# A change to a kernel

A Trainium2 kernel in raw Bass. Each change is traced through the code before it is run; then its result is given, and at the end why.

## The inputs

From the reference program:

~~~python
D_MODEL = 1024
BATCH = 1
SEQ = 512
DEPTH = 1
DSA_PATTERNS = ((128, 1), (512, 4), (2048, 16))
DSA_GROUPS = 3
DSA_HEADS = 8
DSA_HEAD_DIM = 64
DSA_WIDTH = DSA_HEADS * DSA_HEAD_DIM
DSA_BLOCK = 128
ROPE_THETA = 10000.0
GDN_HEADS = 8
GDN_KEY_DIM = 64
GDN_VAL_DIM = 64
GDN_K_WIDTH = GDN_HEADS * GDN_KEY_DIM
GDN_V_WIDTH = GDN_HEADS * GDN_VAL_DIM
GDN_CONV = 4
GDN_CHUNK = 64
NORM_EPS = 1e-6
IN_SIZES = (
    DSA_GROUPS * 3 * DSA_WIDTH,
    DSA_WIDTH,
    2 * GDN_K_WIDTH + GDN_V_WIDTH,
    GDN_V_WIDTH,
    GDN_HEADS,
    GDN_HEADS,
    D_MODEL,
    D_MODEL,
)
IN_WIDTH = sum(IN_SIZES)
GRID_W = 64
CTX_LEN = 256
HEAD_DIM = D_MODEL // 16
A_HEADS = 4
B_HEADS = 4
C_HEADS = 8
A_WIDTH = A_HEADS * HEAD_DIM
B_WIDTH = B_HEADS * HEAD_DIM
C_WIDTH = C_HEADS * HEAD_DIM
MIX_WIDTH = A_WIDTH + B_WIDTH + C_WIDTH
HGRN_CHUNK = 16
HGRN_F_FLOOR = 1e-20
RWKV_W_RANK = 64
RWKV_A_RANK = 64
RWKV_G_RANK = 128
RWKV_LN_EPS = 64e-5
NA_WIN_ROWS = 8
NA_WIN_COLS = 16
def setup_inputs(seed=0):
    out = dict(first_inputs(seed))
    for name, value in second_inputs(seed + 1).items():
        if name != "x":
            out[name + "_2"] = value
    return out
def setup_inputs(seed=0):
    import zlib
    import numpy as np
    out = dict(_drawn_inputs(seed))
    spreads = {}
    factors = {'gdn_norm_w': 3.034,
     'ctx_2': 13.748,
     'norm1_gain_2': 8.0,
     'norm2_gain_2': 37.808,
     'b_ada_2': 2.973,
     'hgrn_gn_gain_2': 64.0,
     'rwkv_w_up_2': 30.384,
     'rwkv_a0_2': 8.0,
     'rwkv_kk_scale_2': 200.0,
     'rwkv_k_a_2': 8.0,
     'rwkv_ln_gain_2': 200.0,
     'rwkv_ln_bias_2': 200.0,
     'na_q_gain_2': 64.0,
     'na_k_gain_2': 64.0,
     'na_rpb_2': 200.0,
     'b_router_group_2': 64.0,
     'b_router_expert_2': 64.0,
     'c_ctx_2': 6.438,
     'rwkv_w0_2': 8.0}
    for name, (base, spread) in spreads.items():
        noise = np.random.default_rng([zlib.crc32(name.encode()), seed]).standard_normal(out[name].shape)
        drawn = base * np.exp(spread * noise) if base else spread * noise
        out[name] = jnp.asarray(drawn.astype(out[name].dtype))
    for name, factor in factors.items():
        out[name] = (out[name] * factor).astype(out[name].dtype)
    return out
~~~

## The kernel

This version passes the check below. Parts that the changes do not touch are left out, as marked.

~~~python
import math
from contextlib import ExitStack
import numpy as np
import concourse.bass as bass
from concourse import mybir
F32 = mybir.dt.float32
ALU = mybir.AluOpType
ACT = mybir.ActivationFunctionType
AX = mybir.AxisListType
P = 128
S = 512
CTX = 256
T2 = CTX + S
D = 1024
KD = D // P
TT = S // P
TC = T2 // P
CT = CTX // P
HD = 64
# ... lines 20 to 34 left out
        self.eng, self.sem, self.n = eng, sem, 0
# ... lines 36 to 41 left out
    turn = 0
# ... lines 43 to 54 left out
        s.sem = dict(zip(names, self.handles))
# ... lines 56 to 64 left out
class Program:
    def __init__(self, sems, **engines):
        self.sems, self.engines = list(sems), engines
def in_turn(*parts, over=None, start=0.0):
    total = over or start + sum(share for share, prog in parts)
    spans, at = [], start
# ... lines 71 to 91 left out
    total = sum(share for share, prog in parts)
    spans, at = [], 0.0
# ... lines 94 to 108 left out
        self.ring, self.tiles, self.at, self.extra = ring, tiles, 0, None
        self.slot = [g % (self.N + 1) if g < wider else (g - wider) % self.N for g in range(len(tiles))]
        self.before = [max((b for b in range(g) if self.slot[b] == self.slot[g]), default=None) for g in range(len(tiles))]
# ... lines 112 to 114 left out
    def take(self, n):
        self.at += n
        return self.at - n
# ... lines 118 to 139 left out
    def __init__(self, nc, K, at, source, folds, banks, plain=0, ready=None):
        self.nc, self.K, self.at, self.source, self.folds, self.banks, self.plain, self.ready = nc, K, at, source, folds, banks, plain, ready
# ... lines 142 to 148 left out
    def halve(eng, ns, sem, x, y, done=0):
# ... lines 150 to 189 left out
    def multiply(self, eng, sem, q, halved=(0, 0, 0, 0)):
# ... lines 191 to 221 left out
        product("X", own(0, 0), plain(0, 0), True).then_inc(sem["prod"], 1)
# ... lines 223 to 234 left out
        product("X", sums(1), diffs(1), False).then_inc(sem["prod"], 1)
# ... lines 236 to 241 left out
        product("X", sums(2), diffs(2), False).then_inc(sem["prod"], 1)
# ... lines 243 to 250 left out
        at, prod = self.at(q), 5 * self.before(q)
# ... lines 252 to 254 left out
        at, prod, copied = self.at(q), 5 * self.before(q), self.copies(q)
# ... lines 256 to 258 left out
    def copy(self, eng, sem, q, i, raw, shape=None, unit=1):
# ... lines 260 to 265 left out
        to, ps = raw(tile)[:, cols.start // unit:cols.stop // unit], shape(ps) if shape else ps
        self.nc.scalar.activation(to, ps, ACT.Copy).then_inc(sem["copied"], 1)
    def add(self, eng, sem, q, i, raw, shape=None, unit=1):
# ... lines 269 to 271 left out
        to, ps = raw(tile)[:, cols.start // unit:cols.stop // unit], shape(ps) if shape else ps
# ... lines 273 to 291 left out
        at, i, g = min(waiting)
        waiting.remove((at, i, g))
        after = next(g, None)
# ... lines 295 to 320 left out
    def __init__(self, outs, func=ACT.Copy):
        self.outs, self.func = outs, func
def projection(nc, K, h, tiles, banks, emptied=None, free=None, by_vector=False):
    n, first, ws = len(tiles), K.stream.take(len(tiles)), K.stream
    def place(t, out):
        bank, at, width = out[0], out[1], out[2]
# ... lines 327 to 376 left out
def feature_tile(to, ctx=True):
    outs = [(1, 0, CTX, part_of(0, CTX), True, to[:, 0:CTX].unsqueeze(1), CTX)] if ctx else []
    return Tile(outs + [(0, 0, S, part_of(CTX, S), True, to[:, -S:].unsqueeze(1), S)])
def token_tile(to, ctx=True):
# ... lines 381 to 388 left out
                sync.dma_start(to, of).then_inc(st.sem["loaded"], 16)
            sync.wait_ge(st.sem["loaded"], 16 * len(pairs))
def first_norm(nc, K, x, h, cos, sin, scratch, pieces, consts, late, sums):
    n = len(pieces)
    rate, acc, square = scratch[:, 0], scratch[:, 1], scratch[:, 2:4]
# ... lines 394 to 397 left out
        for i, (to, of) in enumerate(pieces):
# ... lines 399 to 402 left out
        for to, of in ((cos, consts["cos1"]), (sin, consts["sin1"])):
# ... lines 404 to 406 left out
        for to, of in late:
            eng.dma_start(to, of).then_inc(sem["late"], 16)
        yield 1.0
        eng.wait_ge(sem["late"], 16 * len(late))
# ... lines 411 to 418 left out
            nc.scalar.activation(acc if k == 0 else square[:, k % 2], x[:, k], ACT.Square).then_inc(sem["squared"], 1)
        eng.wait_ge(sem["vecs"], 16)
        eng.wait_ge(sem["summed"], 1)
        nc.scalar.activation(rate, K.psum[:, sums], ACT.Ln, scale=1.0 / D, bias=K.eps).then_inc(sem["rooted"], 1)
        eng.wait_ge(sem["rooted"], 1)
        nc.scalar.activation(rate, rate, ACT.Exp, scale=-0.5).then_inc(sem["rooted"], 1)
    def tensor(eng, sem):
        yield 1.5 / 24 * 168 / 281
        eng.wait_ge(sem["const"], 16)
        eng.wait_ge(sem["added"], KD - 1)
        nc.tensor.matmul(K.psum[:, sums], K.ones, acc, start=True, stop=True).then_inc(sem["summed"], 1)
# ... lines 430 to 433 left out
            eng.wait_ge(sem["squared"], k + 1)
# ... lines 435 to 440 left out
        eng.wait_ge(sem["rooted"], 2)
# ... lines 442 to 451 left out
    nc.scalar.activation(rstd, K.psum[:, bank, :n_tok], ACT.Ln, scale=1.0 / D, bias=K.eps).then_inc(sem["rooted"], 1)
    eng.wait_ge(sem["rooted"], done + 1)
    nc.scalar.activation(rstd, rstd, ACT.Exp, scale=-0.5).then_inc(sem["rooted"], 1)
# ... lines 455 to 462 left out
                eng.wait_ge(sem["loaded"], 16)
            if k >= 2:
                eng.wait_ge(sem["used"], k - 1)
            nc.scalar.activation(square[:, k % 2], ctx[:, k], ACT.Square).then_inc(sem["squared"], 1)
# ... lines 467 to 469 left out
    def tensor(eng, sem):
        for k in range(KD):
            yield 0.32 + 0.03 * k
            eng.wait_ge(sem["squared"], k + 1)
            nc.tensor.matmul(K.psum[:, bank, :CTX], K.ones, square[:, k % 2], start=(k == 0), stop=(k == KD - 1)).then_inc(sem["used"], 1)
    def vector(eng, sem):
        link = Chain(eng, sem["v"])
# ... lines 477 to 479 left out
                eng.wait_ge(sem["loaded"], 16)
                eng.wait_ge(sem["rooted"], 2)
            link(nc.vector.scalar_tensor_tensor(out(k), ctx[:, k], gain[:, k:k + 1], K.rstd[:, 1, :CTX], ALU.mult, ALU.mult))
            nc.vector.tensor_scalar(out(k), out(k), shift[:, k:k + 1], None, ALU.add)
    return Program(["loaded", "squared", "used", "rooted", "v"], sync=sync, scalar=scalar, tensor=tensor, vector=vector)
# ... lines 485 to 488 left out
        nc.scalar.activation(r1, K.psum[:, sums[0]], ACT.Ln, scale=1.0 / D, bias=K.eps).then_inc(sem["rooted"], 1)
        eng.wait_ge(sem["rooted"], 1)
        nc.scalar.activation(r1, r1, ACT.Exp, scale=-0.5).then_inc(sem["rooted"], 1)
        eng.wait_ge(sem["scaled"], 1)
        nc.scalar.activation(r12, r12, ACT.Ln, scale=1.0 / D, bias=K.eps).then_inc(sem["rooted"], 1)
        eng.wait_ge(sem["rooted"], 3)
        nc.scalar.activation(r12, r12, ACT.Exp, scale=-0.5).then_inc(sem["rooted"], 1)
        for k in range(KD):
            eng.wait_ge(sem["scaled"], k + 3)
            nc.scalar.activation(out(k), out(k), ACT.Identity, bias=shift[:, k:k + 1]).then_inc(K.h2_ready, 1)
    def vector(eng, sem):
        link = Chain(eng, sem["v"])
        yield 0.0
        link(nc.vector.tensor_tensor(both, gain, gain2, ALU.mult))
        eng.wait_ge(sem["rooted"], 2)
        link(nc.vector.tensor_tensor(r12, r1, r1, ALU.mult))
        nc.vector.tensor_tensor(r12, r12, K.psum[:, sums[1]], ALU.mult).then_inc(sem["scaled"], 1)
        eng.wait_ge(sem["rooted"], 4)
        nc.vector.tensor_tensor(r12, r12, r1, ALU.mult).then_inc(sem["scaled"], 1)
        eng.wait_ge(sem["scaled"], 2)
        for k in range(KD):
            nc.vector.scalar_tensor_tensor(out(k), x[:, k], both[:, k:k + 1], r12, ALU.mult, ALU.mult).then_inc(sem["scaled"], 1)
# ... lines 511 to 516 left out
    bank = lambda g: (0, 2, 3, 5)[g % NB]
# ... lines 518 to 523 left out
        eng.wait_ge(sem["turned"], len(groups))
        weights.request(eng, 2 * weights.EARLY)
    def gpsimd(eng, sem):
        yield 0.0
        nc.gpsimd.tensor_scalar(count1, K.count, 1.0, None, ALU.add)
# ... lines 529 to 541 left out
            m.then_inc(sem["turned"], 1)
# ... lines 543 to 545 left out
            eng.wait_ge(sem["turned"], g + 1)
# ... lines 547 to 552 left out
    return Program(["turned", "copied"], sync=sync, gpsimd=gpsimd, tensor=tensor, scalar=scalar)
# ... lines 554 to 558 left out
    def gpsimd(eng, sem):
        yield 0.0
        eng.wait_ge(K.weighted, KD)
        halving, folding = two.halve(eng, nc.gpsimd, sem, h, diffs), two.fold(eng, nc.gpsimd, sem, two.plain)
        for step in (halving, folding, halving, folding, folding, folding, halving, halving):
            next(step)
        for q in range(two.plain + 1, n):
            yield q / n
            for _ in two.fold(eng, nc.gpsimd, sem, q):
                pass
    def tensor(eng, sem):
        for q in range(n):
            for at in two.multiply(eng, sem, q, (1, 2, 3, 4)):
                yield (q + at) / n
# ... lines 573 to 603 left out
            nc.vector.tensor_tensor(to, of, by, ALU.mult).then_inc(sem["turned"], 1)
# ... lines 605 to 627 left out
    def gpsimd(eng, sem):
        yield n / (n + nz)
        eng.wait_ge(K.normed, KD)
        eng.wait_ge(ws.used, first)
        for _ in two.halve(eng, nc.gpsimd, sem, h, diffs):
            pass
        for q in range(nz // 2):
            for _ in two.fold(eng, nc.gpsimd, sem, q):
                pass
# ... lines 637 to 688 left out
    def tensor(eng, sem):
        for t, x in enumerate(tiles):
            yield t / nt
            if t >= nb:
                eng.wait_ge(sem["read"], t - nb + 1)
            nc.tensor.matmul(K.psum[:, banks[t % nb], :n], K.rot, x, start=True, stop=True).then_inc(sem["rotated"], 1)
# ... lines 695 to 871 left out
            def turn(u):
                pe.wait_ge(sem["exped"], 2 * u + 2)
                if u >= 2:
                    copied(pe, u - 2)
                for par in range(2):
                    for j in range(keys(u)):
                        at = (2 * par + j) * P
                        ins = nc.tensor.transpose(K.psum[:, 4 + u % 2, at:at + P], s_sb[:, u % 3, par, j * P:(j + 1) * P], K.ident[:])
                ins.then_inc(sem["turned"], 1)
# ... lines 881 to 1011 left out
def first_block(nc, K, a, x1):
    top = ExitStack()
    def sb(name, shape, stack=top):
        return stack.enter_context(nc.sbuf_tensor(name, shape, F32))
# ... lines 1016 to 1019 left out
    def hold(name, shape):
        return held.enter_context(nc.sbuf_tensor(name, shape, F32, side="right"))
# ... lines 1022 to 1048 left out
    def sb(name, shape):
        return nc.alloc_sbuf_tensor(name, shape, F32, side="right")
    K.vecs2, K.rows2, K.reset = sb("vecs2", [P, N_VECS2]), sb("rows2", [P, 768]), sb("reset", [P, T2])
    at = 0
    def take(n):
        nonlocal at
        at += n
        return K.vecs2[:, at - n:at]
# ... lines 1057 to 1065 left out
ADA_GROUPS, ADA_PARTS, ADA_SLOTS = 3, 4, 4
# ... lines 1067 to 1100 left out
def merge_stage(nc, K, a, h, x1, spare, gatedB, merged):
    ph = ExitStack()
    def sb(name, shape):
        return ph.enter_context(nc.sbuf_tensor(name, shape, F32))
# ... lines 1105 to 1116 left out
    with Stage(nc, "merge", "gated", "taken", "v", *two.SEMS, *[f"ada{j}" for j in range(ADA_SLOTS)],
# ... lines 1118 to 1140 left out
        def _(pe):
# ... lines 1142 to 1154 left out
            def turn(g):
                pe.wait_ge(sem["adapted"], g + 1)
                if g >= 1:
                    pe.wait_ge(sem["modded"], g)
                for q in range(4):
                    m = nc.tensor.transpose(K.psum[:, banks + 1, q * P:(q + 1) * P], out[:, g % 2, q * P:(q + 1) * P], K.ident[:])
                m.then_inc(sem["turned"], 1)
# ... lines 1162 to 1170 left out
        def _(act):
# ... lines 1172 to 1174 left out
            def gate(q, i):
                two.whole(act, sem, q, i)
                nc.scalar.activation(raw(q)(i), raw(q)(i), ACT.Sigmoid).then_inc(sem["gated"], 1)
# ... lines 1178 to 1199 left out
        def _(dve):
            link = Chain(dve, sem["v"])
            def modulate(g):
                dve.wait_ge(sem["turned"], g + 1)
                ps = K.psum[:, banks + 1].rearrange("p (q j w) -> p q j w", q=4, w=32)[:, :, :, 0:2]
                bias = K.b_ada[:, 16 * g:16 * g + 16].rearrange("p (j q) -> p q j", q=4)
# ... lines 1206 to 1229 left out
def out_project(nc, K, src, x, gain, banks, sums, buffers, diffs, folds):
    n, ws = KD // 2, K.stream
    first, acc, square = ws.take(KD), buffers[:, 0:2], buffers[:, 2:4]
    two = Pairs(nc, K, lambda q: first + 2 * q, lambda q: (src, diffs), folds, banks, plain=1)
    def gpsimd(eng, sem):
        for q in range(n):
            yield q / n
            for _ in two.fold(eng, nc.gpsimd, sem, q):
                pass
    def tensor(eng, sem):
        for q in range(n):
            for at in two.multiply(eng, sem, q, (1, 2, 3, 4)):
                yield (q + at) / n
        eng.wait_ge(sem["summed"], 2 * (KD - 2))
        for i in range(2):
            nc.tensor.matmul(K.psum[:, sums[i]], K.ones, acc[:, i], start=True, stop=False)
        for i in range(2):
            eng.wait_ge(sem["squared"], 2 * (KD - 1) + i + 1)
            nc.tensor.matmul(K.psum[:, sums[i]], K.ones, square[:, i], start=False, stop=True)
    def vector(eng, sem):
        def total(t, which=(0, 1)):
# ... lines 1251 to 1292 left out
    def scalar(eng, sem):
        for t in range(KD):
            yield (t // 2 + (0.65 + 0.5 * (t % 2) if t < 2 else 0.93 + 0.13 * (t % 2))) / n
            two.whole(eng, sem, t // 2, t % 2)
            for i in range(2):
                if t >= 2:
                    eng.wait_ge(sem["summed"], 2 * (t - 2) + i + 1)
                to = acc[:, i] if t == 0 else square[:, i]
                nc.scalar.activation(to, x[:, t], ACT.Square, scale=gain[:, t:t + 1] if i else 1.0).then_inc(sem["squared"], 1)
    return Program(["squared", "summed"] + two.SEMS, sync=ws.requests(first, KD), gpsimd=gpsimd, tensor=tensor, vector=vector, scalar=scalar)
def early_project(nc, K, a, ring, mix_h, mix_n, x, gain, tiles, banks):
    src = [mix_h[:, 0], mix_h[:, 1]] + [mix_n[:, k] for k in range(4)]
    n = len(tiles)
    def sync(eng, sem):
        for i, t in enumerate(tiles):
# ... lines 1308 to 1310 left out
            eng.dma_start(ring[:, i % 2, 0:2], a["wo2"][t][:, 0:2]).then_inc(sem[f"w{i % 2}"], 16)
            eng.dma_start(ring[:, i % 2, 2:6], a["wo2"][t][:, 4:8]).then_inc(sem[f"w{i % 2}"], 16)
    def tensor(eng, sem):
        for i, t in enumerate(tiles):
            for k in range(6):
                if k % 2 == 0:
                    yield 0.1 + 0.88 * (i + k / 6) / n
                if k == 0:
                    eng.wait_ge(sem[f"w{i % 2}"], 32 * (i // 2 + 1))
                    if i >= 2:
                        eng.wait_ge(sem["taken"], i - 1)
                m = nc.tensor.matmul(K.psum[:, banks[i % 2]], ring[:, i % 2, k], src[k], start=(k == 0), stop=(k == 5))
            m.then_inc(sem["done"], 1)
    def vector(eng, sem):
        for i, t in enumerate(tiles):
            yield min(1.0, 0.1 + 0.88 * (i + 1.1) / n)
            eng.wait_ge(sem["done"], i + 1)
            nc.vector.scalar_tensor_tensor(x[:, t], K.psum[:, banks[i % 2]], gain[:, t:t + 1], x[:, t], ALU.mult, ALU.add).then_inc(sem["taken"], 1)
    return Program(["w0", "w1", "done", "taken"], sync=sync, tensor=tensor, vector=vector)
class Logits:
    def __init__(self, nc, stack, gain, shift):
# ... lines 1332 to 1334 left out
        self.gained = small[:, KD * N_LOGITS:n].rearrange("p (k n) -> p k n", k=KD)
        self.base, self.br = small[:, n:n + N_LOGITS], small[:, n + N_LOGITS:n + 2 * N_LOGITS]
        n += 2 * N_LOGITS
        self.last = small[:, n:n + N_LOGITS + 1]
        n += N_LOGITS + 1
        self.rate, self.std = small[:, n:n + TT], small[:, n + TT:n + 2 * TT]
        self.gain, self.shift = gain, shift
# ... lines 1342 to 1375 stand in the diff
        eng.wait_ge(sem["added"], KD - 2)
        nc.tensor.matmul(K.psum[:n_lg, LOGITS], pre.last, acc, start=False, stop=False)
        eng.wait_ge(sem["squared"], KD)
        nc.tensor.matmul(K.psum[:n_lg, LOGITS], pre.last, K.tmp[:, (KD - 1) % 2], start=False, stop=True).then_inc(sem["logits"], 1)
        eng.wait_ge(sem["lifted"], 1)
        for t in range(TT):
            m = nc.tensor.transpose(K.psum[:, BACK, t * n_lg:(t + 1) * n_lg], raw[:, t * P:(t + 1) * P], K.ident[:n_lg, :n_lg])
        m.then_inc(sem["back"], 1)
    def gpsimd(eng, sem):
        yield 0.0
        nc.gpsimd.memset(pre.gained, 0.0).then_inc(sem["gained"], 1)
        nc.gpsimd.memset(pre.last, 0.0).then_inc(sem["zeroed"], 1)
        eng.wait_ge(sem["zeroed"], 1)
        nc.gpsimd.memset(pre.last[:, N_LOGITS:], 1.0).then_inc(sem["gained"], 1)
        eng.wait_ge(sem["small"], 16 * len(loads))
        eng.wait_ge(sem["gained"], 1)
        nc.gpsimd.tensor_tensor(pre.gained[:, :, :N_LOGITS], pre.wr, over_heads(pre.gain, N_LOGITS), ALU.mult).then_inc(sem["gained"], 1)
    def vector(eng, sem):
        def add(t):
            eng.wait_ge(sem["squared"], t + 1)
            if t >= 2:
                eng.wait_ge(sem["added"], t - 1)
            nc.vector.tensor_tensor(acc, acc, K.tmp[:, t % 2], ALU.add).then_inc(sem["added"], 1)
        yield 1.0
        for t in range(KD):
            eng.wait_ge(sem["done"], t + 1)
# ... lines 1402 to 1408 stand in the diff
        yield 1.0
        for t in range(KD):
            eng.wait_ge(sem["taken"], t + 1)
            if t >= 3:
                eng.wait_ge(sem["added"], t - 2)
            nc.scalar.activation(acc if t == 0 else K.tmp[:, t % 2], x[:, t], ACT.Square).then_inc(sem["squared"], 1)
        eng.wait_ge(sem["logits"], 1)
        nc.scalar.activation(raw, K.psum[:n_lg, LOGITS], ACT.Copy).then_inc(sem["lifted"], 1)
        eng.wait_ge(sem["back"], 1)
        nc.scalar.activation(pre.rate, K.psum[:, BACK, 0:TT * n_lg].rearrange("p (t n) -> p t n", n=n_lg)[:, :, N_LOGITS], ACT.Ln,
                             scale=1.0 / D, bias=K.eps).then_inc(sem["rooted"], 1)
# ... lines 1420 to 1423 left out
def over_heads(ap, n=HD):
    shape = list(ap.shape) + [n]
    return ap.unsqueeze(len(ap.shape)).broadcast_to(shape)
def over_rows(ap, n):
    return ap.unsqueeze(1).broadcast_to([ap.shape[0], n] + list(ap.shape[1:]))
def beats(nc, K, bank, n):
    for i in range(n):
        nc.tensor.matmul(K.psum[:, bank, 0:P], K.ident, K.ones, start=True, stop=True)
# ... lines 1432 to 1434 left out
SEED, FIRST_LEVEL, PRELUDE = 8, 3, 0.4
def invert(nc, K, at, xt, n_batch, early, work, lanes, banks, seeds, seed_banks, apart):
    btw, xw, yw = work
    late = HD - early
# ... lines 1439 to 1459 left out
    total, pre = len(steps), PRELUDE
# ... lines 1461 to 1478 left out
    def tensor(eng, sem):
# ... lines 1480 to 1505 left out
        def spread(g):
            eng.wait_ge(sem["packed"], g + 1)
            for i, r in enumerate(rows):
                m = nc.tensor.matmul(row(g, i), seeds.rep[:, r], of_group(seeds.own, g), start=True, stop=True)
            m.then_inc(sem["spread"], 1)
# ... lines 1511 to 1551 left out
    def vector(eng, sem):
# ... lines 1553 to 1568 left out
        def begin(s):
# ... lines 1570 to 1573 left out
            wide = lambda x: x.rearrange("p i (g c) -> p i g c", c=SEED)
# ... lines 1575 to 1668 left out
    def tensor(eng, sem):
        for t in range(nt):
            yield (t + 0.5) / nt
            eng.wait_ge(sem["squared"], t + 1)
            if t >= nb:
                eng.wait_ge(sem["scaled"], t - nb + 1)
            nc.tensor.matmul(root(t), K.head_ones, K.tmp[:, t % 2, :n(t)], start=True, stop=True).then_inc(sem["summed"], 1)
# ... lines 1676 to 1695 left out
    def tensor(eng, sem):
        for t, x in enumerate(tiles):
            yield (t + 0.15) / nt
            eng.wait_ge(sem["squared"], t + 1)
            if t >= nb:
                eng.wait_ge(sem["floored"], t - nb + 1)
            nc.tensor.matmul(K.psum[:, banks[t % nb], :n(t)], K.head_ones, K.tmp[:, t % 2, :n(t)], start=True, stop=True).then_inc(sem["summed"], 1)
# ... lines 1703 to 1746 left out
    def gpsimd(eng, sem):
        yield 0.0
        nc.gpsimd.tensor_copy(wide[:, 0], over_heads(g[:].rearrange("p t h -> p (t h)"))).then_inc(sem["wide"], 1)
        nc.gpsimd.tensor_copy(wide[:, 1], over_heads(beta[:].rearrange("p t h -> p (t h)"))).then_inc(sem["wide"], 1)
# ... lines 1751 to 1838 left out
    def gpsimd(eng, sem):
        for b in range(n):
            yield (b + 0.6) / n
            eng.wait_ge(sem["exped"], b + 1)
            if b >= 2:
                eng.wait_ge(sem["used"], b - 1)
            nc.gpsimd.tensor_tensor(dec2[:, b % 2, 0], dec[:, b % 2], over_rows(K.before, 4), ALU.mult)
            nc.gpsimd.tensor_tensor(dec2[:, b % 2, 1], dec[:, b % 2], over_rows(K.upto, 4), ALU.mult).then_inc(sem["masked"], 1)
# ... lines 1847 to 1912 left out
    def sb(name, shape, stack=ph):
        return stack.enter_context(nc.sbuf_tensor(name, shape, F32))
# ... lines 1915 to 1963 left out
    def gpsimd(eng, sem):
        for q in range(n):
            yield q / n
            for _ in two.fold(eng, nc.gpsimd, sem, q):
                pass
# ... lines 1969 to 2198 left out
    def tensor(eng, sem):
        left = sem["taken"] if taken is None else taken
        for g, group in enumerate(groups):
            yield g / n
            if g >= nb:
                eng.wait_ge(left, g - nb + 1)
            for j, x in enumerate(group):
                m = nc.tensor.transpose(K.psum[:, banks[g % nb], j * P:(j + 1) * P], x, K.ident)
            m.then_inc(sem["turned"], 1)
# ... lines 2208 to 2378 left out
def hgrn(nc, K, h2, mix, others, x1):
    ph = ExitStack()
    def sb(name, shape, stack=ph):
        return stack.enter_context(nc.sbuf_tensor(name, shape, F32))
# ... lines 2383 to 2387 left out
    kv, states = (whole(x).rearrange("p (j n x) -> p j n x", j=NCH, n=4) for x in (k, c))
    o, square = (whole(e)[:, i * 1024:(i + 1) * 1024].rearrange("p (t x) -> p t x", t=TT) for i in range(2))
# ... lines 2390 to 2430 left out
def neighbourhood(nc, K, q, k, v, vw, mix, table, none, s_sb, pt_sb, stat):
# ... lines 2432 to 2451 left out
    def take(p, ps, inverse, link):
        to = by_column(mix[:, p % 4])[:, p // 4]
        rows = lambda x: x.rearrange("p (r n) -> p r n", n=NA_COLS)
        link(nc.vector.tensor_copy(to, rows(ps)))
        return nc.vector.tensor_tensor(to, to, rows(inverse), ALU.mult)
    inner = attention(nc, K, items, ready, s_sb, pt_sb, stat, take, range(4), range(4, 6), 6)
    return Program(inner.sems + [f"windowed{b}" for b in range(NA_BLOCKS)], sync=sync, **inner.engines)
def rwkv_projections(nc, K, h2, p_mix, px, diffs, folds, banks):
# ... lines 2460 to 2463 left out
    order = (2, 3, 4, 5, 6, 7, 0, 1)
# ... lines 2465 to 2474 left out
    def gpsimd(eng, sem):
        yield 0.0
        nc.gpsimd.memset(px[:, :, 0:1], 0.0)
        nc.gpsimd.memset(px[:, :, CTX + 1:CTX + 2], 0.0)
        nc.gpsimd.memset(px[:, :, T2 + 2:], 0.0).then_inc(sem["zeroed"], 1)
        for q in range(n):
            yield max(0.0, during(q, -0.1))
            for _ in two.fold(eng, nc.gpsimd, sem, q):
                pass
# ... lines 2484 to 2536 left out
    def vector(eng, sem):
        link = Chain(eng, sem["v"])
        def shift(t, i, segs):
# ... lines 2540 to 2579 left out
def rwkv_gates(nc, K, p_mix, up_w, g_T, bank):
    def tensor(eng, sem):
        for t in range(TT):
            yield t / TT
            if t >= 1:
                eng.wait_ge(sem["copied"], t)
            nc.tensor.matmul(K.psum[:, bank, 0:256], p_mix[:, 8, CTX + t * P:CTX + (t + 1) * P], up_w[:, 2], start=True, stop=True).then_inc(sem["done"], 1)
    def scalar(eng, sem):
        for t in range(TT):
            yield (t + 0.5) / TT
            eng.wait_ge(sem["done"], t + 1)
            nc.scalar.activation(g_T[:, t], K.psum[:, bank, 0:256], ACT.Copy).then_inc(sem["copied"], 1)
    return Program(["done", "copied"], tensor=tensor, scalar=scalar)
def rwkv_early(nc, K, p_mix, kk, v_T, g_T, up_w, bank):
    tiles = [kk[:, m, at:at + n] for m in range(2) for at, n in ((0, S), (S, CTX))]
    vjobs = [p_mix[:, 4 + m, j * P:(j + 1) * P] for j in range(NCH) for m in range(2)]
    return in_turn(
        (4, rwkv_scales(nc, K, p_mix, kk)),
# ... lines 2598 to 2672 stand in the diff
    e_tot = sb("etot", [P, 2, NCH])
    with ExitStack() as p2:
        kd, ak, lw = sb("kd", [P, 2, T2], p2), sb("ak", [P, 2, T2], p2), sb("lw", [P, 2, T2], p2)
        both = sb("c", [P, 2, 2, T2], p2)
        ce, ci = both[:, 0], both[:, 1]
        bias = sb("bias", [P, 2, 2, 3 * NCH], p2)
        chain = in_turn(
            (15, rwkv_rates(nc, K, d, up_w, p_mix, kk, k_, kd, ak, lw, ci, ce, e_tot, bias, bonus, range(4))),
            (54, rwkv_decays(nc, K, kk, r_, kd, ak, lw, ci, ce, at, kke, koT, re, e_tot, range(6),
                             rwkv_scores(nc, K, d, r_, kk, kd, ak, both, bias, at, bt, cd, (lw[:], p_mix[:, 4:6]), p_mix[:, 8], range(6)))))
        weave(nc, f"ru{d}", chain, filler)
    xt = sb("xt", [P, NCH, 4, P])
    with ExitStack() as p2:
        invert_stage(nc, K, f"ri{d}", at, xt, NCH, d * HD, inverse_buffers(lambda n, shape: sb(n, shape, p2), "inv", 3),
                     Seeds(rep, *(sb(n, [P, 4 * NCH, SEED], p2) for n in ("own", "seed", "part"))), lanes=3)
# ... lines 2688 to 2697 stand in the diff
    pieces = ((0, S), (S, CTX))
    def tensor(eng, sem):
        for j in range(4):
            yield j / 8
            if j >= 2:
                eng.wait_ge(sem["sig"], j - 1)
            for x, (at_, n) in enumerate(pieces):
                ins = nc.tensor.matmul(K.psum[:, banks[2 * (j % 2) + x], :n], up_w[rows, j // 2, (j % 2) * P:(j % 2 + 1) * P],
                                       p_mix[rows, 6 + j // 2, at_:at_ + n], start=True, stop=True)
            ins.then_inc(sem["up"], 1)
# ... lines 2708 to 2747 left out
def rwkv_decays(nc, K, kk, r_, kd, ak, lw, ci, ce, at, kke, koT, re, e_tot, banks, scores):
    share = 12 / 54
    ko = at[:].rearrange("p c i x t -> p (c i x t)").rearrange("p (w m t) -> p w m t", w=2, m=2)
    def vector(eng, sem):
        by_chunk = lambda x: x.rearrange("p m (c n) -> p m c n", n=P)
        yield 0.0
        nc.vector.tensor_tensor(by_chunk(lw[:]), over_heads(e_tot[:], P), by_chunk(ci), ALU.subtract).then_inc(sem["diffed"], 1)
# ... lines 2755 to 2798 left out
    def gpsimd(eng, sem):
        yield share
        eng.wait_ge(sem["scaled"], 2)
        for at_ in scores.engines["gpsimd"](eng, sem):
            yield share + (1 - share) * at_
    return Program(["diffed", "exped", "scaled", "turned", "copied"] + scores.sems, tensor=tensor, scalar=scalar, vector=vector, gpsimd=gpsimd)
def rwkv_products(nc, K, d, kke, koT, bt, cd, xt, v_T, re, e_tot, y, kz, wu, moves, end):
# ... lines 2806 to 2808 left out
    with Stage(nc, f"rw{d}", "keyed", "kcopied", "solved", "scopied", "moved", "mtaken", "read", "rtaken", "begun", "btaken", "scaled", "weighed", "v") as st:
        sem = st.sem
        @st.block.tensor
        def _(pe):
# ... lines 2813 to 2831 left out
            def move(j):
# ... lines 2833 to 2847 left out
                lat = j - CT
# ... lines 2849 to 2866 left out
            def weigh():
                bonus = end[1]
# ... lines 2869 to 2904 left out
        def _(dve):
            link = Chain(dve, sem["v"])
            if end:
                r_, bonus, mean, v, g = end
# ... lines 2909 to 2950 left out
            def read(n):
                i, lat = outs[n]
                if n >= 2:
                    pe.wait_ge(sem["taken"], n - 1)
                for m in range(2):
                    ins = nc.tensor.matmul(K.psum[:, 2 + n % 2, m * P:(m + 1) * P], re[:, m, lat * P:(lat + 1) * P], states[:, i, m], start=True, stop=True)
                ins.then_inc(sem["out"], 1)
# ... lines 2958 to 2971 left out
            def take(n):
                i, lat = outs[n]
                dve.wait_ge(sem["out"], n + 1)
                nc.vector.tensor_tensor(y[:, lat], y[:, lat], K.psum[:, 2 + n % 2, 0:2 * P], ALU.add).then_inc(sem["taken"], 1)
# ... lines 2976 to 3094 left out
    def gpsimd(eng, sem):
        for j in range(NCH):
            t, ts, es = views(j)
            x = j % 2
            yield (j + 0.4) / (NCH + 1)
            eng.wait_ge(sem["raised"], 2 * j + 1)
            nc.gpsimd.tensor_tensor(kb[:, x, 1], kd[:, :, t], ek[:, x], ALU.mult)
            nc.gpsimd.tensor_tensor(kc[:, x, 1], kd[:, :, es], ekc[:, x], ALU.mult).then_inc(sem["pooled"], 1)
# ... lines 3103 to 3226 left out
def experts(nc, K, a, x1, mod, gains, out, result, expert_w, pre):
# ... lines 3228 to 3230 left out
    def sb(name, shape, stack=ph, dt=F32):
        return stack.enter_context(nc.sbuf_tensor(name, shape, dt))
# ... lines 3233 to 3252 left out
class ExpertWeights:
    N, EARLY, SOON = 9, 4, 6
# ... lines 3255 to 3271 left out
    def rest(self, nc, stack):
        assert nc.sbuf_base <= self.room
        stack.enter_context(nc.sbuf_tensor("m_room", [P, (self.room - nc.sbuf_base) // 4 + self.EARLY * KD * D_EXP], F32))
# ... lines 3275 to 3332 left out
def experts_stage(nc, K, a, h_tok, rank, result, W, weights, slots, place_rest, pos, kept, share, lots, lots_i, n_lots, gain_row, out, pre):
# ... lines 3334 to 3338 left out
    with Stage(nc, "moe", "selected", "half", "gathered", "xcopied", "gated", "made", "turned", "tcopied", "rcopied", "stored", "placed",
# ... lines 3340 to 3379 left out
        def _(pe):
# ... lines 3381 to 3398 left out
            def turn(i):
                pe.wait_ge(sem["made"], 2 * i + 2)
                if i >= 1:
                    pe.wait_ge(sem["tcopied"], i)
                lots_turn(nc, K, W).then_inc(sem["turned"], 1)
# ... lines 3404 to 3498 left out
        def _(dve):
# ... lines 3500 to 3504 left out
            def total(t):
# ... lines 3506 to 3568 left out
def second_block(nc, K, a, x1, out):
    ph = ExitStack()
    def sb(name, shape, stack=ph):
        return stack.enter_context(nc.sbuf_tensor(name, shape, F32))
    mod, gains = K.mod, K.gains
    with ExitStack() as p1:
        mix_h = sb("mix_h", [P, 2, S], p1)
        far, inputs, pr, pn = K.far, K.inputs, ExitStack(), ExitStack()
        h2, (q, k, v) = K.h2, K.nqkv
        hgrn(nc, K, h2, mix_h, (q, k, v), x1)
        late = sb("late", [P, 7168], p1)
        of_late = lambda lo, hi, n: late[:, lo:hi].rearrange("p (t n) -> p t n", n=n)
        mix_r, mix_n, kk = of_late(0, 1024, S), of_late(1024, 3072, S), of_late(3072, 4608, T2)
        v_T, g_T = of_late(4608, 6144, 256), of_late(6144, 7168, 256)
        diffs, folds = quarters(late[:, 0:4096].rearrange("p (i k n) -> p i k n", i=4, n=CTX)), of_late(4096, 6144, KD // 2 * P)
        room = -(-nc.sbuf_base // 32) * 32
        p_mix, up_w = sb("p_mix", [P, 9, T2], pr), sb("r_up", [P, 3, 256], pr)
        rep = sb("r_rep", [P, SEED, P], pr)
# ... lines 3587 to 3597 left out
        with ExitStack() as p4:
            s_sb, pt_sb, stat = sb("n_s", [P, 2, 2, 4 * P], p4), sb("n_pt", [P, 2, 2, 4 * P], p4), sb("n_stat", [P, 20], p4)
            vw = sb("n_vw", [P, NA_BLOCKS, 2, 512], p4)
            weave(nc, "na", neighbourhood(nc, K, q, k, v, vw, mix_n, table, none, s_sb, pt_sb, stat),
                  rwkv_early(nc, K, p_mix, kk, v_T, g_T, up_w, 7))
        pn.close()
        far.close()
        K.ring_stack.close()
# ... lines 3606 to 3613 stand in the diff
        weave(nc, "po2", last_project(nc, K, a, wide, mix_r, x1, gain, K.mixed, expert_w, pre, loads), end, table=LOG_EXP)
        pr.close()
    experts(nc, K, a, x1, mod, gains, out, result, expert_w, pre)
    ph.close()
N_VECS2 = 16 + 48 + 8 + 8 + 8 + 9 + 18 + 2 + 8 + 1 + SLOTS + N_EXP
def build(nc, a, out):
    Stage.turn = 0
    K = Kept()
    top = ExitStack()
    def sb(name, shape):
        return top.enter_context(nc.sbuf_tensor(name, shape, F32))
# ... lines 3625 to 3636 left out
    x1 = sb("x1", [P, KD, S])
# ... lines 3638 to 3640 left out
    ring = K.ring_stack.enter_context(nc.sbuf_tensor("wring", [P, Stream.N, KD * P], F32, side="right"))
    flat = lambda x: x.rearrange("p k n -> p (k n)")
    w1, w2 = ([flat(a[x][i]) for i in range(a[x].shape[0])] for x in ("w1f", "w2f"))
    values, outs = ([flat(a[x][i]) for i in range(a[x].shape[0])] for x in ("w1v", "wo1"))
# ... lines 3645 to 3649 left out
    K.h_emptied, K.z_emptied, K.z_gated, K.mixed, K.x_again, K.weighted, K.tables, K.normed, K.h2_ready = (
        nc.alloc_semaphore(n) for n in ("h_emptied", "z_emptied", "z_gated", "mixed", "x_again", "weighted", "tables", "normed", "h2_ready"))
# ... lines 3652 to 3665 left out
def constants():
# ... lines 3667 to 3678 left out
    rep = np.stack([(i // SEED == j // SEED) & (i % SEED == r) for r in range(SEED)], 1)
# ... lines 3680 to 3684 left out
    order = np.stack([(j % 4 == t) & (j // 4 == i % 32) for t in range(TT)], 1)
# ... lines 3686 to 3764 left out
~~~

## The check

Each version is built for the chip and then run in the instruction-level simulator with its race detector on. The run must end, and the outputs must be finite and agree with the reference within bounds. A version can fail by a data race, a semaphore race, a deadlock, NaN or inf, wrong values, a read of memory that it has not written, or a refusal by the build. The simulator fills memory that was never written with NaN and refuses most reads of bytes that still belong to an earlier tile. The race detector takes semaphore waits and drains, with what follows from them, as order. Queue order serves between TensorE's matmuls and transposes, except in the row-tile case below; on another engine it does not order a compute instruction's write after an earlier compute instruction's read, whatever the distance. It also counts as data races, when nothing orders them, two engines on one PSUM bank and 32-partition quadrant, reads included; two matmuls from different row tiles of one tiling mode into one bank and quadrant; and two Pool instructions in which different Q7 cores both read or both write the same 16 partitions, the cores being counted from each operand's start partition. A wait on an engine's compute instruction covers its earlier compute instructions. Most reads of SBUF or PSUM bytes last written under another tensor's name are refused, padding included.

## Change 1, to the kernel above

~~~diff
--- before.py
+++ after.py
@@ -1342,34 +1342,30 @@
 N_LOGITS, LOGITS, BACK = 36, 3, 4
 def last_project(nc, K, a, wide, mix_r, x, gain, mixed, weights, pre, loads):
     acc, raw, n_lg = K.rstd[:, 1], K.tmp[:N_LOGITS + 1, 0], N_LOGITS + 1
-    bank = lambda t: t if t < 5 else t - 5
+    bank = lambda t: (0, 2, 5, 6)[t % 4]
     def sync(eng, sem):
         yield 0.0
         for to, of in loads:
             eng.dma_start(to, of).then_inc(sem["small"], 16)
-        for t in range(KD):
-            eng.dma_start(wide[:, t], a["wo2"][t][:, 2:4]).then_inc(sem["loaded"], 16)
+        eng.dma_start(wide, a["wo2"][:, :, 2:4].rearrange("t p k n -> p t k n")).then_inc(sem["loaded"], 16)
         for c in range(weights.SOON):
             weights.request(eng, c)
     def tensor(eng, sem):
-        yield 0.1
+        yield 0.5
         eng.wait_ge(sem["small"], 16 * len(loads))
         for k in range(KD):
-            m = nc.tensor.matmul(K.psum[:, 6, :N_LOGITS], pre.shift[:, k:k + 1].broadcast_to([P, P]), pre.wr[:, k], start=(k == 0), stop=(k == KD - 1))
+            m = nc.tensor.matmul(K.psum[:, 1, :N_LOGITS], pre.shift[:, k:k + 1].broadcast_to([P, P]), pre.wr[:, k], start=(k == 0), stop=(k == KD - 1))
         m.then_inc(sem["shifted"], 1)
         yield 1.0
-        eng.wait_ge(mixed, 1)
-        eng.wait_ge(sem["loaded"], 16 * KD)
+        eng.wait_ge(mixed, TT)
+        eng.wait_ge(sem["loaded"], 16)
         for t in range(KD):
-            if t >= 5:
-                eng.wait_ge(sem["taken"], t - 4)
+            if t >= 4:
+                eng.wait_ge(sem["taken"], t - 3)
             for k in range(2):
-                if t == 0 and k == 1:
-                    eng.wait_ge(mixed, 2)
                 m = nc.tensor.matmul(K.psum[:, bank(t)], wide[:, t, k], mix_r[:, k], start=(k == 0), stop=(k == 1))
             m.then_inc(sem["done"], 1)
         eng.wait_ge(sem["gained"], 3)
-        eng.wait_ge(sem["taken"], LOGITS + 1)
         for k in range(KD):
             eng.wait_ge(sem["taken"], k + 1)
             nc.tensor.matmul(K.psum[:n_lg, LOGITS], pre.gained[:, k], x[:, k], start=(k == 0), stop=False)
@@ -1402,7 +1398,7 @@
             nc.vector.scalar_tensor_tensor(x[:, t], K.psum[:, bank(t)], gain[:, t:t + 1], x[:, t], ALU.mult, ALU.add).then_inc(sem["taken"], 1)
             if t == 0:
                 eng.wait_ge(sem["shifted"], 1)
-                nc.vector.tensor_tensor(pre.base, K.psum[:, 6, :N_LOGITS], pre.br, ALU.add)
+                nc.vector.tensor_tensor(pre.base, K.psum[:, 1, :N_LOGITS], pre.br, ALU.add)
             if t >= 2:
                 add(t - 1)
     def scalar(eng, sem):
@@ -2598,75 +2594,148 @@
         (26, l2(nc, K, tiles, lambda t: (S, CTX)[t % 2], [1.0] * 4, 1e-24, [bank])),
         (8, turns(nc, K, vjobs, lambda g, ps: nc.vector.tensor_copy(v_T[:, 2 * g:2 * g + 2], ps.rearrange("p (j n) -> p j n", j=2)), [bank])),
         (8, rwkv_gates(nc, K, p_mix, up_w, g_T, bank)), over=50)
-def rwkv(nc, K, ph, p_mix, kk, v_T, g_T, up_w, mix, filler, rep):
+def rwkv(nc, K, ph, p_mix, kk, v_T, g_T, up_w, mix, filler, rep, sq):
     def sb(name, shape, stack=ph):
         return stack.enter_context(nc.sbuf_tensor(name, shape, F32))
     bonus, y = sb("r_bonus", [P, 2, S]), sb("r_y", [P, TT, 256])
     r_, k_ = p_mix[:, 0:2], p_mix[:, 2:4]
     mean = sb("r_mean", [P, 32])
+    at = sb("r_at", [P, NCH, 4, 2, HD])
     for d in range(2):
-        rwkv_direction(nc, K, d, up_w, r_, k_, p_mix, kk, v_T, bonus, y, filler(d), rep, (r_, bonus, mean, v_T[:, CT:CT + TT], g_T))
-    sq = sb("r_sq", [P, TT, 256])
-    return rwkv_end(nc, K, y, mean, sq, bonus[:].rearrange("p m t -> p (m t)").rearrange("p (t n) -> p t n", t=TT), g_T, mix, (5, 7))
-def rwkv_end(nc, K, y, mean, sq, extra, g, mix, banks):
-    stat = mean[:, 16:32]
-    heads = lambda x: x.rearrange("p t (h d) -> p (t h) d", d=HD)
-    side = lambda x, m: x[:, :, m * P:(m + 1) * P]
+        moves, re = rwkv_direction(nc, K, d, up_w, r_, k_, p_mix, kk, v_T, bonus, y, filler(d), rep, (r_, bonus, mean, v_T[:, CT:CT + TT], g_T), at)
+    states = kk.rearrange("p m t -> p (m t)").rearrange("p (c m n) -> p c m n", c=NCH, m=2)
+    return rwkv_end(nc, K, moves, states, re, y, mean, sq, bonus[:].rearrange("p m t -> p (m t)").rearrange("p (t n) -> p t n", t=TT), g_T, mix)
+def rwkv_end(nc, K, moves, states, re, y, mean, sq, extra, g, mix):
+    order = ORDER[1]
+    outs = [(i, j - CT) for i, j in enumerate(order) if j >= CT]
+    total, var = mean[:, 16:32], mean[:, 0:16]
+    out_bank, mix_bank = (2, 3, 5, 6), (7, 4)
+    heads = lambda x: x.rearrange("p (h d) -> p h d", d=HD)
+    out = lambda n: K.psum[:, out_bank[n], 0:2 * P]
+    of = lambda x, n: x[:, 4 * outs[n][1]:4 * outs[n][1] + 4]
+    def tensor(eng, sem):
+        def carry(n):
+            nc.tensor.matmul(out(n), K.ident, y[:, outs[n][1]], start=True, stop=False)
+        def step(i):
+            eng.wait_ge(sem["state"], i)
+            for m in range(2):
+                ins = nc.tensor.matmul(K.psum[:, i % 2, m * P:(m + 1) * P], moves[:, order[i], m], states[:, i, m], start=True, stop=True)
+            ins.then_inc(sem["stepped"], 1)
+        def read(n):
+            i, lat = outs[n]
+            eng.wait_ge(sem["state"], i)
+            for m in range(2):
+                ins = nc.tensor.matmul(out(n)[:, m * P:(m + 1) * P], re[:, m, lat * P:(lat + 1) * P], states[:, i, m], start=False, stop=(m == 1))
+            ins.then_inc(sem["out"], 1)
+        def turn(n):
+            lat = outs[n][1]
+            if n >= 2:
+                eng.wait_ge(K.mixed, n - 1)
+            for m in range(2):
+                to, side = K.psum[:, mix_bank[n % 2], m * P:(m + 1) * P], slice(m * P, (m + 1) * P)
+                nc.tensor.matmul(to, extra[:, lat, side], K.ident, start=True, stop=False)
+                if m == 0:
+                    eng.wait_ge(sem["scaled"], n + 1)
+                ins = nc.tensor.matmul(to, g[:, lat, side], K.ident, start=False, stop=True)
+            ins.then_inc(sem["turned"], 1)
+        yield 0.0
+        carry(0)
+        step(1)
+        carry(1)
+        step(2)
+        read(0)
+        carry(2)
+        step(3)
+        read(1)
+        carry(3)
+        step(4)
+        read(2)
+        read(3)
+        yield 0.6
+        for n in range(TT):
+            turn(n)
     def vector(eng, sem):
         link = Chain(eng, sem["v"])
-        yield 0.0
-        link(nc.vector.tensor_reduce(stat, heads(y[:]), AX.X, ALU.add))
-        link(nc.vector.tensor_scalar(stat, stat, 1.0 / HD, None, ALU.mult))
-        for t in range(0, TT, 2):
-            part = slice(t * 4, t * 4 + 8)
-            nc.vector.tensor_tensor(heads(y[:, t:t + 2]), heads(y[:, t:t + 2]), over_heads(stat[:, part]), ALU.subtract).then_inc(sem["centred"], 1)
-        yield 0.3
-        eng.wait_ge(sem["squared"], 2)
-        eng.wait_ge(sem["centred"], 2)
-        nc.vector.tensor_reduce(stat, heads(sq[:]), AX.X, ALU.add).then_inc(sem["summed"], 1)
-        yield 0.5
-        eng.wait_ge(sem["rooted"], 2)
-        for m in range(2):
-            yield 0.6 + 0.2 * m
-            ym = side(y, m)
-            by_head = ym.rearrange("p t (h d) -> p t h d", d=HD)
-            link(nc.vector.tensor_tensor(by_head, by_head, over_heads(stat.rearrange("p (t h) -> p t h", t=TT)[:, :, 2 * m:2 * m + 2]), ALU.mult))
-            link(nc.vector.tensor_tensor(ym, ym, side(g, m), ALU.mult))
-            nc.vector.tensor_tensor(ym, ym, side(extra, m), ALU.add).then_inc(sem["gated"], 1)
-    def tensor(eng, sem):
-        yield 0.05
-        beats(nc, K, 0, 20)
-        yield 0.4
-        beats(nc, K, 0, 5)
-        for m in range(2):
-            yield 0.75 + 0.2 * m
-            if m:
-                beats(nc, K, 0, 4)
-            eng.wait_ge(sem["gated"], m + 1)
-            for t in range(TT):
-                ins = nc.tensor.transpose(K.psum[:, banks[m], t * P:(t + 1) * P], y[:, t, m * P:(m + 1) * P], K.ident)
-            ins.then_inc(sem["turned"], 1)
+        def step(i):
+            eng.wait_ge(sem["stepped"], i)
+            nc.vector.tensor_tensor(states[:, i + 1], K.psum[:, i % 2, 0:2 * P].rearrange("p (m n) -> p m n", m=2), moves[:, order[i], 2:4], ALU.add).then_inc(sem["state"], 1)
+        def centre(n):
+            eng.wait_ge(sem["out"], n + 1)
+            link(nc.vector.tensor_reduce(of(total, n), heads(out(n)), AX.X, ALU.add))
+            nc.vector.scalar_tensor_tensor(heads(y[:, outs[n][1]]), over_heads(of(total, n)), -1.0 / HD, heads(out(n)), ALU.mult, ALU.add).then_inc(sem["centred"], 1)
+        def gate(n):
+            eng.wait_ge(sem["centred"], n + 1)
+            lat = outs[n][1]
+            nc.vector.tensor_tensor(g[:, lat], y[:, lat], g[:, lat], ALU.mult).then_inc(sem["gated_last"], 1)
+        def spread(n):
+            eng.wait_ge(sem["squared"], n + 1)
+            nc.vector.tensor_reduce(of(var, n), heads(sq[:, outs[n][1]]), AX.X, ALU.add).then_inc(sem["summed"], 1)
+        def scale(n):
+            eng.wait_ge(sem["rooted"], n + 1)
+            if n < TT - 1:
+                eng.wait_ge(sem["gated"], n + 1)
+            else:
+                eng.wait_ge(sem["gated_last"], 1)
+            by_head = heads(g[:, outs[n][1]])
+            nc.vector.tensor_tensor(by_head, by_head, over_heads(of(var, n)), ALU.mult).then_inc(sem["scaled"], 1)
+        yield 0.0
+        nc.vector.tensor_copy(states[:, 1], moves[:, order[0], 2:4]).then_inc(sem["state"], 1)
+        step(1)
+        step(2)
+        centre(0)
+        step(3)
+        centre(1)
+        step(4)
+        centre(2)
+        spread(0)
+        spread(1)
+        centre(3)
+        gate(3)
+        spread(2)
+        scale(0)
+        scale(1)
+        spread(3)
+        scale(2)
+        scale(3)
     def scalar(eng, sem):
-        for t in range(2):
-            yield 0.25
-            eng.wait_ge(sem["centred"], t + 1)
-            nc.scalar.activation(sq[:, 2 * t:2 * t + 2], y[:, 2 * t:2 * t + 2], ACT.Square).then_inc(sem["squared"], 1)
-        yield 0.45
-        eng.wait_ge(sem["summed"], 1)
-        nc.scalar.activation(stat, stat, ACT.Ln, scale=1.0 / HD, bias=K.eps_ln).then_inc(sem["rooted"], 1)
-        eng.wait_ge(sem["rooted"], 1)
-        nc.scalar.activation(stat, stat, ACT.Exp, scale=-0.5).then_inc(sem["rooted"], 1)
-        for m in range(2):
-            yield 0.78 + 0.2 * m
-            eng.wait_ge(sem["turned"], m + 1)
-            nc.scalar.activation(mix[:, m], K.psum[:, banks[m]], ACT.Copy).then_inc(K.mixed, 1)
-    return Program(["centred", "squared", "summed", "rooted", "gated", "turned", "v"], vector=vector, tensor=tensor, scalar=scalar)
+        def square(n):
+            eng.wait_ge(sem["centred"], n + 1)
+            nc.scalar.activation(sq[:, outs[n][1]], y[:, outs[n][1]], ACT.Square).then_inc(sem["squared"], 1)
+        def root(n):
+            eng.wait_ge(sem["summed"], n + 1)
+            nc.scalar.activation(of(var, n), of(var, n), ACT.Ln, scale=1.0 / HD, bias=K.eps_ln).then_inc(sem["logged"], 1)
+            eng.wait_ge(sem["logged"], n + 1)
+            nc.scalar.activation(of(var, n), of(var, n), ACT.Exp, scale=-0.5).then_inc(sem["rooted"], 1)
+        def take(n):
+            lat = outs[n][1]
+            eng.wait_ge(sem["turned"], n + 1)
+            nc.scalar.activation(mix[:, :, lat * P:(lat + 1) * P], K.psum[:, mix_bank[n % 2], 0:2 * P].rearrange("p (m n) -> p m n", m=2), ACT.Copy).then_inc(K.mixed, 1)
+        yield 0.0
+        square(0)
+        square(1)
+        square(2)
+        root(0)
+        root(1)
+        square(3)
+        root(2)
+        take(0)
+        root(3)
+        for n in range(1, TT):
+            take(n)
+    def gpsimd(eng, sem):
+        yield 0.0
+        for n in range(TT - 1):
+            lat = outs[n][1]
+            eng.wait_ge(sem["centred"], n + 1)
+            nc.gpsimd.tensor_tensor(g[:, lat], y[:, lat], g[:, lat], ALU.mult).then_inc(sem["gated"], 1)
+    return Program(["state", "stepped", "out", "centred", "squared", "gated", "gated_last", "summed", "logged", "rooted", "scaled", "turned", "v"],
+                   tensor=tensor, vector=vector, scalar=scalar, gpsimd=gpsimd)
 RATE = -math.exp(-0.5)
-def rwkv_direction(nc, K, d, up_w, r_, k_, p_mix, kk, v_T, bonus, y, filler, rep, end):
+def rwkv_direction(nc, K, d, up_w, r_, k_, p_mix, kk, v_T, bonus, y, filler, rep, end, at):
     ph = ExitStack()
     def sb(name, shape, stack=ph):
         return stack.enter_context(nc.sbuf_tensor(f"r{d}_{name}", shape, F32))
-    at, bt = sb("at", [P, NCH, 4, 2, HD]), sb("bt", [P, NCH, 4, P])
+    bt = sb("bt", [P, NCH, 4, P])
     cd = sb("cd", [P, TT, 2, 4, P])
     kke, re = sb("kke", [P, 2, T2]), K.rstd
     koT = sb("koT", [P, NCH, 4 * P])
@@ -2688,10 +2757,11 @@
     with ExitStack() as p2:
         moves = at[:].rearrange("p c i x t -> p (c i x t)").rearrange("p (c w n) -> p c w n", c=NCH, w=4)
         kz, wu = sb("kz", [P, 2, 2, 4 * HD], p2), sb("wu", [P, 2, 2, 4 * HD], p2)
-        states = sb("states", [P, NCH, 2, P], p2)
         rwkv_products(nc, K, d, kke, koT, bt, cd, xt, v_T, re, e_tot, y, kz, wu, moves, end if d else None)
-        rwkv_scan(nc, K, d, moves, states, re, y)
+        if d == 0:
+            rwkv_scan(nc, K, d, moves, sb("states", [P, NCH, 2, P], p2), re, y)
     ph.close()
+    return moves, re
 def rwkv_rates(nc, K, d, up_w, p_mix, kk, k_, kd, ak, lw, ci, ce, e_tot, bias, bonus, banks):
     rows = slice(d * HD, (d + 1) * HD)
     border = HD - 1 if d == 0 else HD
@@ -3606,8 +3676,9 @@
         ring = sb("wo_ring", [P, 2, 6, P], pr)
         gain = mod[:, 16:24, 0]
         end = rwkv(nc, K, pr, p_mix, kk, v_T, g_T, up_w, mix_r,
-                   lambda d: early_project(nc, K, a, ring, mix_h, mix_n, x1, gain, range(4 * d, 4 * d + 4), (6, 7)), rep)
-        wide = sb("wo2", [P, KD, 2, P], pr)
+                   lambda d: early_project(nc, K, a, ring, mix_h, mix_n, x1, gain, range(4 * d, 4 * d + 4), (6, 7)), rep,
+                   ring[:].rearrange("p i k n -> p (i k n)")[:, 0:TT * 256].rearrange("p (t n) -> p t n", t=TT))
+        wide = late[:, 1024:3072].rearrange("p (t k n) -> p t k n", t=KD, k=2)
         expert_w, pre = ExpertWeights(nc, K, a, ph, x1, room), Logits(nc, ph, gains[:, 2], mod[:, 24:32, 0])
         loads = [(pre.wr, a["w_router"]), (pre.br, a["b_router"])]
         result = nc.dram_tensor("expert_rows", (STORED * SLOTS, D), F32).ap()
~~~

### Trace

1. The diff, hunk by hunk.
 - `last_project`: output banks become (0,2,5,6) by `t % 4`. Eight `wide` DMAs become one (`loaded` 16). The shift matmul moves to bank 1 and to 0.5. The wait on `mixed` becomes TT=4, and the wait `LOGITS + 1` goes.
 - Its vector part reads bank 1 for `pre.base`.
 - `rwkv`: `at` is allocated there as `r_at`, and `sq` arrives as a view of `ring`. `rwkv_end` is rewritten per chunk and takes over the d=1 scan, with `states` as a view of `kk`.
 - `rwkv_direction`: `at` becomes an argument, `rwkv_scan` runs for d=0 only, and `moves, re` are returned.
 - `second_block`: `wide` becomes `late[:, 1024:3072]`.

2. Shapes. `kk` is [P,2,768], 1536 floats, viewed as 6×2×128 = 1536. `ring` has 2·6·128 = 1536 floats, and `sq` takes 1024 of them. `at` has 6·4·2·64 = 3072 floats, and `moves` takes 4×128 per chunk. `wide` is 8·2·128 = 2048 = 3072−1024. All fit.

3. Does anyone still need the borrowed bytes?
 - `late` 0:1024 is `mix_r`, 1024:3072 is `mix_n`, 3072:4608 is `kk`, and `v_T` and `g_T` follow. `mix_n` is last read by `early_project`, in the weave `ru1`. `kk` is handed to `rwkv_rates`, `rwkv_decays` and `rwkv_scores` there, and not to `rwkv_products`.
 - `ring` is read only by `early_project`. The new writes come in `po2`, with the stage `rw1` between.
 - Names: `states` and `wide` write and read under `late`, and `sq` under `wo_ring`. `states[:, 1]` is written by `tensor_copy` first, and each `sq` chunk by `square(n)` before `spread(n)`.

4. Space. At `ExpertWeights`, `pr` loses `sq` (4096 bytes) and `wide` (8192) and gains `at` (12288), so the base is unchanged. Inside d=1 `states` no longer adds 6144. Could expert chunks fetched in `po2` land on `ring`, now live there? Their placement is in lines 3255 to 3271, left out; no shown line puts them there.

5. The scan by hand. `ORDER` is left out; the printed calls fit latent chunks at i=2..5.
 - Vector: copy gives `state`=1; `step(1)`..`step(4)` give 2..5 and write `states` 2..5.
 - PE: `step(1)` waits 1, `step(2)` waits 2, `read(0)` (i=2) waits 2, `step(3)` and `read(1)` wait 3, `step(4)` and `read(2)` wait 4, `read(3)` (i=5) waits 5. Every state read has been counted.
 - `step` alternates banks 0 and 1. PE `step(3)` writes bank 1 after `state`≥3, so vector `step(1)` has read it; `step(4)` on bank 0 waits 4, after vector `step(2)`.

6. Accumulation. `carry(n)` starts a 256-column group in bank 2, 3, 5 or 6, and both halves of `read(n)` use `start=False`. Does any other start hit that bank in between? Steps use 0 and 1, and each `out_bank` serves one n, so the bits stay set and reads add onto `y`. In `turn` the second half's `start=True` clears bits of bank 7 or 4, but as the Trainium skill's PSUM page says, bits only and not data; the first half has already received both products.

7. `centre(n)` waits `out` n+1, which covers `carry(n)`'s read of `y`, so overwriting `y` is ordered. It has one PSUM input per instruction; the other input is `total` in SBUF. The `link` on the reduce orders `total` before its use. Result: sum·(−1/64) + value, the old centring.

8. Gate and scale. Pool computes `g*y` for n=0..2 after `centred` n+1, and vector does n=3. `scale(n)` waits `gated` n+1 or `gated_last` 1, plus `rooted` n+1. Each semaphore has one incrementing engine. Pool operands are SBUF, all from partition 0, so each core keeps its 16 partitions. `root` orders Ln before Exp with `logged`. The sum (g·y·rstd)ᵀ + extraᵀ equals the old formula, and `take` puts m and token where the old transposes did.

9. Deadlock?
 - Vector: `spread(0)` and `spread(1)` need squares 1 and 2, which scalar issues after centres 0 and 1. Scalar's `square(2)` needs `centre(2)`, which precedes both spreads. `root(0)` and `root(1)` follow. Then `centre(3)` frees `square(3)`.
 - `scale(0)` frees PE `turn(0)`, so `take(0)` passes; `root(3)` needs `spread(3)`, which stands before `scale(2)` and needs only `square(3)`. Then `scale(3)`, `turn(3)`, `take(3)`.
 - `turn(2)` and `turn(3)` wait `K.mixed` 1 and 2, so banks 7 and 4 are read before being rewritten.
 - PE's 0.5 part waits only on the `small` loads. Pool's leading part from `last_project` waits on those and its own memsets. No cycle appears.

10. Banks in `last_project`. The shift matmul in bank 1 follows `read(3)`, whose `state`≥5 covers vector `step(3)`'s read. The main loop starts at `mixed`≥4, which implies `turned` 4, `scaled` 4 and all earlier vector reads; so 0, 2, 5 and 6 are free. t=4 waits `taken` 1 and t=7 waits 4, matching the four-bank turn. The removed wait protected bank 3, which outputs no longer use; LOGITS=3 was last read by `centre(1)`. BACK=4 was last read by `take(3)`, counted in `mixed`.

11. `re` is `K.rstd`, and `acc = K.rstd[:, 1]`. Can the first Square overwrite `re` too soon? It waits `taken` 1, behind `done` 1, behind `mixed` 4, which PE passes after `read(3)`. That chain closes it.

12. The DMA. The source `t p k n -> p t k n` has 256-float runs, and the destination row is contiguous in the same t, k, n order. One increment of 16 meets the wait of 16.

13. No fault is found. The riskiest new access is the reuse of `kk`, `ring` and `K.rstd` in `po2`; stage separation covers the first two, and `eng.wait_ge(mixed, TT)` the last. Unseen placement of the expert weights and `ORDER` remain as risk. The forecast is a pass.

Verdict before the run: it passes the check (chance of passing: 82 in 100).

### Result

The version passed the check. It also gave the right result on a Trainium2 chip.

## Why change 1 passed

A near version failed with a semaphore race:

~~~text
SemaphoreRace: DVE (I-13920) waits for semaphore $142 po2_1_gated >= 1, which can be met by Pool (I-14039) (incremented it to 1) and also by DVE (I-13915) (incremented it to 4): on hardware the wait may pass after either.
~~~

From that version to this one:

~~~diff
--- before.py
+++ after.py
@@ -2667,5 +2667,5 @@
             eng.wait_ge(sem["centred"], n + 1)
             lat = outs[n][1]
-            nc.vector.tensor_tensor(g[:, lat], y[:, lat], g[:, lat], ALU.mult).then_inc(sem["gated"], 1)
+            nc.vector.tensor_tensor(g[:, lat], y[:, lat], g[:, lat], ALU.mult).then_inc(sem["gated_last"], 1)
         def spread(n):
             eng.wait_ge(sem["squared"], n + 1)
@@ -2673,5 +2673,8 @@
         def scale(n):
             eng.wait_ge(sem["rooted"], n + 1)
-            eng.wait_ge(sem["gated"], n + 1)
+            if n < TT - 1:
+                eng.wait_ge(sem["gated"], n + 1)
+            else:
+                eng.wait_ge(sem["gated_last"], 1)
             by_head = heads(g[:, outs[n][1]])
             nc.vector.tensor_tensor(by_head, by_head, over_heads(of(var, n)), ALU.mult).then_inc(sem["scaled"], 1)
@@ -2726,5 +2729,5 @@
             eng.wait_ge(sem["centred"], n + 1)
             nc.gpsimd.tensor_tensor(g[:, lat], y[:, lat], g[:, lat], ALU.mult).then_inc(sem["gated"], 1)
-    return Program(["state", "stepped", "out", "centred", "squared", "gated", "summed", "logged", "rooted", "scaled", "turned", "v"],
+    return Program(["state", "stepped", "out", "centred", "squared", "gated", "gated_last", "summed", "logged", "rooted", "scaled", "turned", "v"],
                    tensor=tensor, vector=vector, scalar=scalar, gpsimd=gpsimd)
 RATE = -math.exp(-0.5)
~~~

The place that could most easily break is the product `g*y`, made by two engines: Pool for n = 0 to 2 and DVE, in `gate(3)`, for the last chunk. Here `gate` increments `gated_last`, and `scale(n)` waits `gated` only `if n < TT - 1`, otherwise `gated_last` 1. Each semaphore then has one incrementing engine, so a count names one set of chunks.

In the near version both engines incremented `gated`, and every `scale(n)` waited `gated` n+1. The message shows it: the DVE wait for `po2_1_gated >= 1` (likely `scale(0)`) can be met by Pool (I-14039), or by DVE (I-13915), likely `gate(3)`. DVE issues `gate(3)` before `scale(0)`, and `gate(3)` waits only on `centred` 4, which orders nothing after Pool's product. So the count could reach 1 from chunk 3 while Pool had not yet written chunk 0's `g`, and `scale(0)` would then multiply an unfinished `g`; that stale value is not run. The rule, that an increment which a wait does not count must not be able to meet it, comes from the message. The split names remove the second source.

The `states`, `sq` and `wide` views hold because each is written under the name it is read by, and `eng.wait_ge(mixed, TT)` keeps the output matmuls of `last_project` behind the last `take` of `rwkv_end`; its DMAs, its shift matmul and its leading Pool part do not wait for it.

The trace in hindsight. The forecast was right. Step 8 decided it: "Each semaphore has one incrementing engine" is the property the near version lacked, and the trace checked it for `gated` and `gated_last`, though without noting that DVE issues `gate(3)` before `scale(0)`. Recounted and sound: 1536 floats for `states`, 2048 for `wide`, and `state` reaching 5. Steps 4 and 5 rested on left-out lines, the placing of the expert weights and `ORDER`; the pass settles both doubts for the simulator, and the right result on the chip agrees for the runs made.

To carry over. When work on one buffer is split between two engines, check that, if both increment one semaphore, each increment that a wait does not count is ordered after that wait or after the increments it counts, above all where the later chunk's engine can run ahead of the earlier chunk's.
